# A change to a kernel

A Trainium2 kernel in Tile for eight cores. Each change is traced through the code before it is run; then its result is given, and at the end why.

## The inputs

From the reference program:

~~~python
D_MODEL = 1024
BATCH = 1
SEQ = 512
DEPTH = 1
HEAD_DIM = 64
DIFF_HEADS = 8
DIFF_VDIM = 2 * HEAD_DIM
NSA_HEADS = 16
NSA_GROUPS = 4
NSA_HPG = NSA_HEADS // NSA_GROUPS
CMP_BLOCK = 32
CMP_STRIDE = 16
CMP_HIDDEN = 256
SEL_BLOCK = 64
SEL_TOP = 16
WINDOW = 512
FORCED_SCORE = 1e4
D_FF = 4 * D_MODEL
ROPE_THETA = 10000.0
EPS = 1e-6
Q_BLOCK = 128
DIFF_QK = DIFF_HEADS * 2 * HEAD_DIM
DIFF_V = DIFF_HEADS * DIFF_VDIM
NSA_Q = NSA_HEADS * HEAD_DIM
NSA_KV = NSA_GROUPS * HEAD_DIM
NSA_GATE = NSA_HEADS * 3
MERGE_GATE = 2 * D_MODEL
COLUMN_SPLITS = (DIFF_QK, DIFF_QK, DIFF_V, NSA_Q, NSA_KV, NSA_KV, NSA_KV, NSA_KV, NSA_KV, NSA_KV, NSA_GATE, MERGE_GATE)
D_IN = DIFF_QK * 2 + DIFF_V + NSA_Q + 6 * NSA_KV + NSA_GATE + MERGE_GATE
kernel_name = "hybrid_diffattn_nsa_gated_block"
~~~

The reference program's inputs, by name, type and shape, before any split over the cores:

~~~text
x: bfloat16 [1, 512, 1024]
ln_mix_g: bfloat16 [1, 1024]
w_in: bfloat16 [1, 1024, 7728]
diff_q_norm_g: bfloat16 [1, 64]
diff_k_norm_g: bfloat16 [1, 64]
diff_lambda_q1: bfloat16 [1, 64]
diff_lambda_k1: bfloat16 [1, 64]
diff_lambda_q2: bfloat16 [1, 64]
diff_lambda_k2: bfloat16 [1, 64]
diff_subln_g: bfloat16 [1, 128]
nsa_q_norm_g: bfloat16 [1, 64]
nsa_k_norm_g: bfloat16 [1, 3, 64]
cmp_pos_k: bfloat16 [1, 32, 64]
cmp_pos_v: bfloat16 [1, 32, 64]
cmp_k_w1: bfloat16 [1, 2048, 256]
cmp_k_w2: bfloat16 [1, 256, 64]
cmp_v_w1: bfloat16 [1, 2048, 256]
cmp_v_w2: bfloat16 [1, 256, 64]
w_proj_diff: bfloat16 [1, 1024, 1024]
w_proj_nsa: bfloat16 [1, 1024, 1024]
w_out: bfloat16 [1, 1024, 1024]
ln_mlp_g: bfloat16 [1, 1024]
w_mlp_up: bfloat16 [1, 1024, 4096]
w_mlp_down: bfloat16 [1, 4096, 1024]
~~~

## The kernel

This version passes the check below.

~~~python
import numpy as np
from concourse import mybir
import concourse.bass as bass
BF = mybir.dt.bfloat16
F16 = mybir.dt.float16
F32 = mybir.dt.float32
ALU = mybir.AluOpType
ACTF = mybir.ActivationFunctionType
AX = mybir.AxisListType
GROUPS = [list(range(8))]
EPS = 1e-6
NEG = -1.0e30
LAMBDA_INIT = 0.2
NT = 4
NBANK = 6
FIN_PE = 3
EVAC_ACT = [[1, 1, 1], [0, 0, 0], [1, 1, 0], [0, 0, 1]]
ORDER = """
f5 g h0 h1 g h2 h1 h2 h1 h0 h1 h2 h3 h2 h1 h0 h3 h2 f30 h1 h3 h0 h2 h1 h2 h1 h3 h2 f7 q10 h0 h3 v20 q10 q10 h0 v20 q10 h3 h0 q10 q10 q20 h0 h3 q10 h3
q00 q20 q10 q20 q20 ci q00 q20 q00 q20 q00 q00 q20 q00 q20 q10 q00 q30 q10 ci q11 q30 q00 ci q00 q30 q11 q20 v00 q00 q11 q30 q20 q31 q30 v00 q30 q11
q11 q30 s10 q31 q11 hd1 q30 s10 q31 q30 s10 q31 q01 q30 hd1 q11 s10 hd1 q11 q31 s10 v01 hd1 q31 q01 hd1 s30 q31 v01 hd1 q11 v01 s30 hd1 v11 v01 q11
dc1 v01 q01 v21 hd1 v11 s30 hd1 q01 hd0 v21 q01 hd1 s30 q31 v21 q01 v11 v21 q31 q01 s30 v31 hd0 q01 q31 q21 dc3 hd0 lam v11 v21 v31 hd0 v11 lam v31
hd0 v31 s00 lam q21 hd0 s20 hd0 s00 v31 q21 hd0 q01 hd0 s00 q21 s20 q01 hd0 s00 gt0 s20 q21 s00 q21 s20 dc0 q21 s20 q21 dc2 s00 gt0 s10 co s10 q21 s00
v30 co q21 s00 co v10 dc0 v30 co gt0 dc0 co s01 dc0 s20 v10 s01 gt0 s10 s01 s12 dc1 s20 s30 dc1 s12 s01 dc1 co s30 dc0 s20 dc1 s12 s01 gt1 dc2 dc1 co
s12 dc2 dc2 dc1 dc0 dc1 s12 dc2 gt0 s30 dc2 s23 gt1 dc3 s03 s23 dc3 dc1 s23 dc2 s03 dc0 s01 s23 dc1 s01 s03 s23 dc3 s01 s03 dc2 s23 s02 dc3 dc0 s23
s03 dc2 s02 dc0 dc3 dc2 s03 gt1 s02 md1 s03 dc0 s02 s03 s22 md1 dc3 gt1 dc3 s22 dc3 s02 md2 dc3 gt1 s22 s21 md2 s22 s02 nc0 s21 s12 s02 s12 s22 s02
md0 s21 nc0 s13 s21 md0 md3 nc0 s21 s13 md3 s12 s13 nc0 s13 s11 nc2 nc0 nc2 s13 nc0 s11 s32 nc0 s11 s13 s32 s11 s13 s11 s32 s13 s11 nc1 s22 s32 s11
s21 nc1 s22 s11 s32 mn0 nc1 s21 mn0 s32 nc1 mn0 nc1 s23 s22 s32 nc1 s21 nc1 s33 nc2 s31 s33 nc2 s32 s33 s31 s33 ot0 s33 nc2 s31 mn1 ot0 nc2 s33 s31
nc2 s33 mn1 s33 ot0 mn1 s31 ot0 ot0 ot0 nc3 s31 ot0 nc3 mn2 s31 ot1 mn2 mn2 s31 ot1 ml0 nc3 ot1 nc3 nc3 nc3 ot2 ml0 nc3 ot1 ml0 ot2 ml0 ot1 ot2 ot1
ot1 mn3 ml0 mn3 mn3 ot2 ml1 ml0 ot2 ml0 ot2 ot2 ot3 ml1 ml2 ml1 ot3 fn0 ot3 fn0 fn0 ot3 ml1 fn0 ml2 ot3 fn0 ot3 fn0 ot3 ml2 ml1 fn0 ml3 ml1 ml1 ml2
ml3 ml3 fn1 ml2 fn1 ml3 ml2 fn1 ml2 fn1 ml3 fn1 fn1 fn1 ml3 ml3 fn2 fn2 fn2 fn2 fn2 fn2 fn3 fn2 fn3 fn3 fn3 fn3
"""
def input_shard_spec():
    a = ("core_a", "core_b", "hbm")
    return {
        "w_mlp_up": (None, None, a),
        "w_mlp_down": (None, a, None),
        "w_proj_diff": (None, None, a),
        "w_proj_nsa": (None, None, a),
        "w_out": (None, None, a),
    }
def _tables():
    half = 32
    inv = (10000.0 ** (-np.arange(half, dtype=np.float32) / half)).astype(np.float32)
    pos = np.arange(512, dtype=np.float32)
    ang = pos[:, None] * inv[None, :]
    c, n = np.cos(ang), np.sin(ang)
    cs = np.stack([np.concatenate([c, c], 1), np.concatenate([-n, n], 1)], 1)
    cs = cs.reshape(4, 128, 2, 64).transpose(1, 0, 2, 3).astype(np.float16).copy()
    cen = np.arange(32, dtype=np.float32) * 16 + 15.5
    angc = cen[:, None] * inv[None, :]
    cc = np.concatenate([np.cos(angc), np.sin(angc)], 1).astype(np.float32)
    return cs, cc
def kernel(tc, ins, outs):
    nc = tc.nc
    V, A, P, T = nc.vector, nc.scalar, nc.gpsimd, nc.tensor
    cs_np, cc_np = _tables()
    cs_d = nc.inline_tensor(cs_np, name="ropecs")
    cc_d = nc.inline_tensor(cc_np, name="ropecc")
    from contextlib import ExitStack
    es = ExitStack()
    with es:
        cst = es.enter_context(tc.sbuf_pool(name="cst", bufs=1))
        wk = es.enter_context(tc.sbuf_pool(name="wk", bufs=4))
        psm = es.enter_context(tc.psum_pool(name="psm", bufs=1))
        def bank(name, tag="A", bufs=NBANK):
            return psm.tile([128, 512], F32, name=name, tag=tag, bufs=bufs)
        def bankT():
            return bank("pT")[:].bitcast(F16).rearrange("p (k n) -> p k n", k=8)
        pid = nc.sync.partition_id()
        grp = pid // 2
        A.preload_act_table_set("natural_log_exp_and_others")
        def bc(src, n):
            return src.broadcast_to([128, n])
        x = cst.tile([128, NT, 1024], BF, name="x")
        xd = ins["x"][0].rearrange("(t p) d -> p t d", p=128)
        grow = cst.tile([1, 1024], BF, name="grow")
        G = cst.tile([128, 8, 64], BF, name="G")
        cs = cst.tile([128, NT, 2, 64], F16, name="cs")
        W = ins["w_in"][0].rearrange("(k p) c -> p k c", p=128)
        wA = [cst.tile([128, 8, 256], BF, name=f"wA{i}") for i in range(2)]
        wV = [cst.tile([128, 8, 128], BF, name="wV0"), cst.tile([128, 8, 134], BF, name="wV1")]
        wC = cst.tile([128, 8, 128], BF, name="wC")
        wG = [cst.tile([128, 8, 128], BF, name=f"wG{i}") for i in range(2)]
        D = nc.sync.dma_start
        DA = nc.scalar.dma_start
        w1 = [cst.tile([128, 16, 256], BF, name=f"w1{i}") for i in range(2)]
        w2 = [cst.tile([128, 2, 64], BF, name=f"w2{i}") for i in range(2)]
        KX = [cst.tile([128, 16, 33], BF, name=f"KX{i}") for i in range(2)]
        pos = cst.tile([16, 2, 128], BF, name="pos")
        gc = cst.tile([32, 64], BF, name="gc")
        cc = cst.tile([32, 64], F32, name="cc")
        lv = cst.tile([128, 4, 64], BF, name="lv")
        slg = cst.tile([128, 1], BF, name="slg")
        wpd = cst.tile([128, 8, 128], BF, name="wpd")
        wpn = cst.tile([128, 8, 128], BF, name="wpn")
        wo = cst.tile([128, 8, 128], BF, name="wo")
        wup = cst.tile([128, 8, 512], BF, name="wup")
        wdn = cst.tile([128, 4, 1024], BF, name="wdn")
        xo = cst.tile([128, NT, 128], BF, name="xo")
        mlgb = cst.tile([128, 128], BF, name="mlgb")
        def lam_vec(i, n):
            D(out=lv[:, i, :], in_=bc(ins[f"diff_lambda_{n}"][0:1, :], 64))
        def cmp_pos(i, sfx):
            D(out=pos[:, i, :], in_=ins[f"cmp_pos_{sfx}"][0].rearrange("(j a) d -> j (a d)", a=2))
        def cmp_w1(i, sfx):
            D(out=w1[i][:], in_=ins[f"cmp_{sfx}_w1"][0].rearrange("(j p) h -> p j h", p=128))
        def cmp_w2(i, sfx):
            D(out=w2[i][:], in_=ins[f"cmp_{sfx}_w2"][0].rearrange("(m p) d -> p m d", p=128))
        D(out=x[:, 0, :], in_=xd[:, 0, :])
        DA(out=grow[:], in_=ins["ln_mix_g"][0:1, :])
        D(out=x[:, 1, :], in_=xd[:, 1, :])
        DA(out=G[:, 0, :], in_=bc(ins["diff_q_norm_g"][0:1, :], 64))
        D(out=x[:, 2, :], in_=xd[:, 2, :])
        D(out=x[:, 3, :], in_=xd[:, 3, :])
        D(out=G[:, 2, :], in_=bc(ins["diff_k_norm_g"][0:1, :], 64))
        D(out=G[:, 4, :], in_=bc(ins["nsa_q_norm_g"][0:1, :], 64))
        D(out=G[:, 6:8, :], in_=ins["nsa_k_norm_g"][0:1, 1:3, :].broadcast_to([128, 2, 64]))
        D(out=cs[:], in_=cs_d[:])
        D(out=wA[0][:, :, 0:128], in_=W[:, :, bass.ds(pid * 128, 128)])
        D(out=wA[0][:, :, 128:256], in_=W[:, :, bass.ds(pid * 128 + 1024, 128)])
        D(out=wV[0][:], in_=W[:, :, bass.ds(pid * 128 + 2048, 128)])
        D(out=wC[:, :, 0:64], in_=W[:, :, bass.ds(grp * 64 + 4096, 64)])
        cmp_pos(0, "k")
        D(out=wC[:, :, 64:128], in_=W[:, :, bass.ds(grp * 64 + 4352, 64)])
        cmp_pos(1, "v")
        D(out=wA[1][:, :, 0:128], in_=W[:, :, bass.ds(pid * 128 + 3072, 128)])
        D(out=wA[1][:, :, 128:192], in_=W[:, :, bass.ds(grp * 64 + 4608, 64)])
        D(out=wA[1][:, :, 192:256], in_=W[:, :, bass.ds(grp * 64 + 5120, 64)])
        lam_vec(0, "q1")
        cmp_w1(0, "k")
        cmp_w2(0, "k")
        cmp_w1(1, "v")
        cmp_w2(1, "v")
        D(out=wV[1][:, :, 0:64], in_=W[:, :, bass.ds(grp * 64 + 4864, 64)])
        D(out=wV[1][:, :, 64:128], in_=W[:, :, bass.ds(grp * 64 + 5376, 64)])
        D(out=wV[1][:, :, 128:134], in_=W[:, :, bass.ds(pid * 6 + 5632, 6)])
        D(out=gc[:], in_=ins["nsa_k_norm_g"][0, 0:1, :].broadcast_to([32, 64]))
        D(out=cc[:], in_=cc_d[:])
        D(out=wG[0][:], in_=W[:, :, bass.ds(pid * 128 + 5680, 128)])
        lam_vec(1, "k1")
        D(out=wG[1][:], in_=W[:, :, bass.ds(pid * 128 + 6704, 128)])
        lam_vec(2, "q2")
        D(out=wpd[:], in_=ins["w_proj_diff"][0].rearrange("(k p) c -> p k c", p=128))
        lam_vec(3, "k2")
        D(out=slg[:], in_=ins["diff_subln_g"].rearrange("o d -> d o"))
        D(out=wpn[:], in_=ins["w_proj_nsa"][0].rearrange("(k p) c -> p k c", p=128))
        D(out=xo[:], in_=xd[:, :, bass.ds(pid * 128, 128)])
        D(out=wo[:], in_=ins["w_out"][0].rearrange("(k p) c -> p k c", p=128))
        D(out=mlgb[:], in_=ins["ln_mlp_g"][:, bass.ds(pid * 128, 128)].broadcast_to([128, 128]))
        D(out=wup[:], in_=ins["w_mlp_up"][0].rearrange("(k p) c -> p k c", p=128))
        D(out=wdn[:], in_=ins["w_mlp_down"][0].rearrange("(k p) c -> p k c", p=128))
        ident = cst.tile([128, 128], F16, name="ident")
        P.memset(ident[:], 1.0)
        P.affine_select(out=ident[:], in_=ident[:], pattern=[[-1, 128]], compare_op=ALU.is_equal, fill=0.0, base=0, channel_multiplier=1)
        ones1 = cst.tile([1, 128], BF, name="ones1")
        V.memset(ones1[:], 1.0)
        epsb = cst.tile([128, 1], F32, name="epsb")
        V.memset(epsb[:], EPS)
        b40 = cst.tile([128, 1], F32, name="b40")
        V.memset(b40[:], 40.0)
        mdiag = cst.tile([128, 128], BF, name="mdiag")
        P.memset(mdiag[:], 0.0)
        P.affine_select(out=mdiag[:], in_=mdiag[:], pattern=[[-1, 128]], compare_op=ALU.is_ge, fill=NEG, base=0, channel_multiplier=1)
        mcmp = cst.tile([128, NT, 31], BF, name="mcmp")
        P.memset(mcmp[:], 0.0)
        P.affine_select(out=mcmp[:], in_=mcmp[:], pattern=[[128, NT], [-16, 31]], compare_op=ALU.is_ge, fill=NEG, base=-31, channel_multiplier=1)
        for i in range(2):
            P.memset(KX[i][:, :, 31:33], 0.0)
        def rsqrt(out, ss, scale, parts=128):
            A.activation(out, ss, ACTF.Ln, scale=scale, bias=epsb[0:parts, :])
            yield
            A.activation(out, out, ACTF.Exp, scale=-0.5)
        gbc = cst.tile([128, 1024], BF, name="gbc")
        def gains():
            pg = [bank("mm"), bank("mm")]
            for h in range(2):
                T.matmul(pg[h][:], ones1[:], grow[:, h * 512:(h + 1) * 512], start=True, stop=True)
            yield
            for h in range(2):
                V.tensor_copy(gbc[:, h * 512:(h + 1) * 512], pg[h][:])
            yield
        for a in (0, 4):
            P.tensor_scalar(G[:, a, :], G[:, a, :], 0.125, None, ALU.mult)
        for a, b in ((1, 0), (3, 2), (5, 4)):
            P.tensor_copy(G[:, a, :], G[:, b, :])
        Gs = cst.tile([128, 8, 64], BF, name="Gs")
        P.tensor_copy(Gs[:, :, 0:32], G[:, :, 32:64])
        P.tensor_copy(Gs[:, :, 32:64], G[:, :, 0:32])
        Ct = [cst.tile([128, 512], F16, name=f"Ct{t}") for t in range(NT)]
        St = [cst.tile([128, 512], F16, name=f"St{t}") for t in range(NT)]
        tabled = [set() for _ in range(NT)]
        def tables(t, h):
            for o, g, i in ((Ct[t], G, 0), (St[t], Gs, 1)):
                P.tensor_tensor(o[:, h * 256:(h + 1) * 256].rearrange("p (g d) -> p g d", d=64), g[:, h * 4:h * 4 + 4],
                                cs[:, t, i, :].unsqueeze(1).broadcast_to([128, 4, 64]), ALU.mult)
        hTs = [cst.tile([128, 4, 512], F16, name=f"hT{i}") for i in range(2)]
        def hT(k, tok=slice(0, 512)):
            return hTs[k // 4][:, k % 4, tok]
        def ht_tile(t):
            sq = wk.tile([128, 1024], BF, name="sqx", bufs=1)
            ss = wk.tile([128, 1], F32, name="ssx")
            A.activation(sq[:], x[:, t, :], ACTF.Square, accum_out=ss[:])
            yield
            rs = wk.tile([128, 1], F32, name="rsx")
            yield from rsqrt(rs[:], ss[:], 1.0 / 1024)
            yield
            xn = wk.tile([128, 1024], F16, name="xn", bufs=2)
            V.tensor_scalar(xn[:], x[:, t, :], rs[:], None, ALU.mult)
            yield
            xg = wk.tile([128, 1024], F16, name="xg", bufs=2)
            V.tensor_tensor(xg[:], xn[:], gbc[:], ALU.mult)
            yield
            pt = [bankT(), bankT()]
            for k in range(8):
                T.transpose(pt[k // 4][:, k % 4, :], xg[:, k * 128:(k + 1) * 128], ident[:])
            yield
            V.tensor_copy(hTs[0][:, :, t * 128:(t + 1) * 128], pt[0][:, 0:4, :])
            yield
            A.copy(hTs[1][:, :, t * 128:(t + 1) * 128], pt[1][:, 0:4, :])
            yield
        qT = [cst.tile([128, 2, 512], F16, name="qT0"), cst.tile([128, 3, 512], F16, name="qT1")]
        v16 = [cst.tile([128, NT, 128], BF, name=f"v{i}") for i in range(2)]
        gates = cst.tile([128, NT, 6], F32, name="gates")
        def qk(t, h):
            tok = slice(t * 128, (t + 1) * 128)
            hs = slice(h * 256, (h + 1) * 256)
            if h not in tabled[t]:
                tabled[t].add(h)
                tables(t, h)
            pa = bank("mm")[:, 0:256]
            for k in range(8):
                T.matmul(pa, hT(k, tok), wA[h][:, k, :], start=k == 0, stop=k == 7)
            yield
            sq = wk.tile([128, 256], F32, name="sqq", bufs=3)
            A.activation(sq[:], pa, ACTF.Square)
            yield
            ss = wk.tile([128, 4], F32, name="ssq", bufs=4)
            V.tensor_reduce(ss[:], sq[:].rearrange("p (g d) -> p g d", d=64), axis=AX.X, op=ALU.add)
            yield
            rq = wk.tile([128, 4], F32, name="rq", bufs=4)
            yield from rsqrt(rq[:], ss[:], 1.0 / 64)
            yield
            qn = wk.tile([128, 256], F16, name="qn", bufs=3)
            V.tensor_tensor(qn[:].rearrange("p (g d) -> p g d", d=64), pa.rearrange("p (g d) -> p g d", d=64),
                            rq[:].unsqueeze(2).broadcast_to([128, 4, 64]), ALU.mult)
            yield
            t1 = wk.tile([128, 256], F16, name="t1", bufs=3)
            t2 = wk.tile([128, 256], F16, name="t2", bufs=3)
            q4 = qn[:].rearrange("p (g h d) -> p g h d", h=2, d=32)
            s4 = St[t][:, hs].rearrange("p (g h d) -> p g h d", h=2, d=32)
            o4 = t2[:].rearrange("p (g h d) -> p g h d", h=2, d=32)
            V.tensor_tensor(o4[:, :, 1, :], q4[:, :, 0, :], s4[:, :, 1, :], ALU.mult)
            V.tensor_tensor(o4[:, :, 0, :], q4[:, :, 1, :], s4[:, :, 0, :], ALU.mult)
            V.tensor_tensor(t1[:], qn[:], Ct[t][:, hs], ALU.mult)
            yield
            rot = wk.tile([128, 256], F16, name="rot", bufs=4)
            V.tensor_tensor(rot[:], t1[:], t2[:], ALU.add)
            yield
            pt = bankT()
            T.transpose(pt[:, 0, :], rot[:, 0:128], ident[:])
            if h == 0:
                T.transpose(pt[:, 1, :], rot[:, 128:256], ident[:])
            else:
                for i in range(2):
                    src = rot[:, 128 + i * 64:192 + i * 64]
                    T.transpose(pt[0:64, 1 + i, :], src, ident[:])
                    T.transpose(pt[64:128, 1 + i, :], src, ident[:])
            yield
            A.copy(qT[h][:, :, tok], pt[:, 0:2 + h, :])
            yield
        def vproj(t, h):
            tok = slice(t * 128, (t + 1) * 128)
            n = 128 + 6 * h
            pb = bank("mm")
            for k in range(8):
                T.matmul(pb[:, 0:n], hT(k, tok), wV[h][:, k, :], start=k == 0, stop=k == 7)
            yield
            A.copy(v16[h][:, t, :], pb[:, 0:128])
            yield
            if h:
                th = wk.tile([128, 6], F32, name="thg")
                V.tensor_scalar(th[:], pb[:, 128:134], -40.0, None, ALU.max)
                yield
                A.activation(th[:], th[:], ACTF.Exp, scale=-1.0)
                yield
                A.activation(gates[:, t, :], th[:], ACTF.Identity, bias=1.0)
                yield
        nlam = cst.tile([128, 1], F32, name="nlam")
        slg8 = cst.tile([128, 1], F32, name="slg8")
        def lam():
            ljunk = cst.tile([128, 64], F32, name="ljunk")
            ls = cst.tile([128, 2], F32, name="ls")
            V.tensor_tensor_reduce(ljunk[:], lv[:, 0, :], lv[:, 1, :], 1.0, 0.0, ALU.mult, ALU.add, ls[:, 0:1])
            V.tensor_tensor_reduce(ljunk[:], lv[:, 2, :], lv[:, 3, :], 1.0, 0.0, ALU.mult, ALU.add, ls[:, 1:2])
            yield
            le = cst.tile([128, 2], F32, name="le")
            A.activation(le[:], ls[:], ACTF.Exp)
            yield
            V.scalar_tensor_tensor(nlam[:], le[:, 1:2], -LAMBDA_INIT, le[:, 0:1], ALU.add, ALU.subtract)
            V.tensor_scalar(slg8[:], slg[:], 1.0 - LAMBDA_INIT, None, ALU.mult)
            yield
        hid = [cst.tile([128, 2, 32], BF, name=f"hid{i}") for i in range(2)]
        vcm = cst.tile([64, 64], BF, name="vcm")
        kcT = cst.tile([128, 32], F16, name="kcT")
        kr = cst.tile([32, 128], F16, name="kr")
        def cmp_in():
            pkv = bank("mm")
            for k in range(8):
                T.matmul(pkv[:], wC[:, k, :], hT(k), start=k == 0, stop=k == 7)
            pp = bank("mm")
            for i in range(2):
                T.matmul(pp[:, i * 16:(i + 1) * 16], pos[:, i, :], ident[0:16, 0:16], start=True, stop=True)
            yield
            for i in range(2):
                V.tensor_copy(KX[i][:, :, 32], pp[:, i * 16:(i + 1) * 16])
            for i in range(2):
                for a in range(2):
                    src = pkv[i * 64:(i + 1) * 64, :].rearrange("p (n j a) -> p a j n", j=8, a=2)
                    V.tensor_copy(KX[i][a * 64:(a + 1) * 64, 0:8, 0:32], src[:, a])
                P.tensor_copy(KX[i][:, 8:16, 0:31], KX[i][:, 0:8, 1:32])
                yield
        def cmp_hid(i):
            ph = bank("mm")
            for m in range(2):
                for j in range(16):
                    T.matmul(ph[:, m * 64:m * 64 + 33], w1[i][:, j, m * 128:(m + 1) * 128], KX[i][:, j, :], start=j == 0, stop=j == 15)
            yield
            phv = ph[:, 0:128].rearrange("p (m n) -> p m n", m=2)
            pbias = wk.tile([128, 2], F32, name="pbias", bufs=2)
            V.tensor_copy(pbias[:], phv[:, :, 32])
            yield
            u = wk.tile([128, 2, 32], F32, name="gu", bufs=2)
            V.tensor_tensor(u[:], phv[:, :, 0:32], pbias[:].unsqueeze(2).broadcast_to([128, 2, 32]), ALU.add)
            yield
            u2 = wk.tile([128, 2, 32], F32, name="gu2", bufs=2)
            V.tensor_tensor(u2[:], u[:], u[:], ALU.mult)
            yield
            V.scalar_tensor_tensor(u2[:], u2[:], 1.0 / 0.044715, u[:], ALU.add, ALU.mult)
            yield
            V.tensor_scalar(u2[:], u2[:], -26.0 / 0.044715, None, ALU.max)
            yield
            th = wk.tile([128, 2, 32], F32, name="gth", bufs=2)
            A.activation(th[:], u2[:], ACTF.Exp, scale=-2 * 0.7978845608028654 * 0.044715)
            yield
            A.activation(th[:], th[:], ACTF.Ln, bias=1.0)
            yield
            A.activation(th[:], th[:], ACTF.Exp, scale=-1.0)
            yield
            V.tensor_tensor(hid[i][:], th[:], u[:], ALU.mult)
            yield
        def cmp_out():
            pc = [bank("mm"), bank("mm")]
            for i in range(2):
                for m in range(2):
                    T.matmul(pc[i][0:32, 0:64], hid[i][:, m, :], w2[i][:, m, :], start=m == 0, stop=m == 1)
            yield
            csq = wk.tile([32, 64], F32, name="csq", bufs=1)
            css = wk.tile([32, 1], F32, name="css", bufs=1)
            A.activation(csq[:], pc[0][0:32, 0:64], ACTF.Square, accum_out=css[:])
            yield
            crs = wk.tile([32, 1], F32, name="crs", bufs=1)
            yield from rsqrt(crs[:], css[:], 1.0 / 64, 32)
            yield
            V.tensor_copy(vcm[0:32, :], pc[1][0:32, 0:64])
            kn = wk.tile([32, 64], F32, name="kn", bufs=1)
            V.scalar_tensor_tensor(kn[:], pc[0][0:32, 0:64], crs[:], gc[:], ALU.mult, ALU.mult)
            ka = wk.tile([32, 64], F32, name="ka", bufs=1)
            kb = wk.tile([32, 64], F32, name="kb", bufs=1)
            c2 = cc[:, 0:32].unsqueeze(1).broadcast_to([32, 2, 32])
            P.tensor_tensor(ka[:].rearrange("p (h d) -> p h d", h=2), kn[:].rearrange("p (h d) -> p h d", h=2), c2, ALU.mult)
            P.tensor_tensor(kb[:, 0:32], kn[:, 32:64], cc[:, 32:64], ALU.mult)
            P.tensor_tensor(kb[:, 32:64], kn[:, 0:32], cc[:, 32:64], ALU.mult)
            krv = kr[:].rearrange("p (d h e) -> p d h e", d=2, h=2)
            bca = lambda a: a.unsqueeze(1).broadcast_to([32, 2, 32])
            P.tensor_tensor(krv[:, :, 0, :], bca(ka[:, 0:32]), bca(kb[:, 0:32]), ALU.subtract)
            P.tensor_tensor(krv[:, :, 1, :], bca(ka[:, 32:64]), bca(kb[:, 32:64]), ALU.add)
            yield
            pt = bankT()
            T.transpose(pt[:, 0, 0:32], kr[:], ident[0:32, 0:32])
            yield
            V.tensor_copy(kcT[:], pt[:, 0, 0:32])
            yield
        sg = [cst.tile([128, 512], F16, name=f"sg{i}") for i in range(2)]
        def gate(i):
            pm = bank("mm")
            for k in range(8):
                T.matmul(pm[:], wG[i][:, k, :], hT(k), start=k == 0, stop=k == 7)
            yield
            e = wk.tile([128, 512], F32, name="ge", bufs=1)
            A.activation(e[:], pm[:], ACTF.Relu, bias=b40[:])
            yield
            A.activation(e[:], e[:], ACTF.Exp, scale=-1.0, bias=b40[:])
            yield
            A.activation(e[:], e[:], ACTF.Ln, bias=1.0)
            yield
            A.activation(sg[i][:], e[:], ACTF.Exp, scale=-1.0)
            yield
        YD = [cst.tile([128, 8, 128], BF, name=f"YD{t}") for t in range(NT)]
        YN = [cst.tile([128, 8, 128], BF, name=f"YN{t}") for t in range(NT)]
        MT = [x[:, t, :].rearrange("p (r c) -> p r c", r=8) for t in range(NT)]
        HT = [cst.tile([128, 8, 128], BF, name=f"HT{t}") for t in range(NT)]
        PR = [w1[t // 2][:].rearrange("p j h -> p (j h)")[:, t % 2 * 1040:t % 2 * 1040 + 1040].rearrange("p (s f) -> p s f", s=8) for t in range(NT)]
        last = []
        def exchange(dst, src, stream, **pattern):
            with tc.issue_after(last[-1]) if last else ExitStack():
                with tc.collective(replica_groups=GROUPS, shared_outs=[dst], sems=1, stream=stream) as c:
                    (recv,) = c.sems
                    inc = c.remote_dma_broadcast_einops(dst, src, remote_sem=recv, **pattern)
                    trigger = c.last_trigger.ins
                    c.wait_inc(recv, inc, acquire=[dst])
            last.append(trigger)
        def allgather(dst, src, stream):
            exchange(dst, src, stream, repeat="R p f -> S p R f")
        def alltoall(dst, src, stream):
            exchange(dst, src, stream, rearrange="R p (S f) -> S p R f")
        ld_ = [cst.tile([128, 2], F32, name=f"ld{t}") for t in range(NT)]
        ln_ = [cst.tile([128, 6], F32, name=f"ln{t}") for t in range(NT)]
        po_ = {}
        def sc(t, pi):
            tok = slice(t * 128, (t + 1) * 128)
            n = (t + 1) * 128 if pi < 3 else 31
            q = qT[min(pi, 1)]
            s = [bank("S"), bank("S")]
            for i in range(2):
                r = slice(i * 64, (i + 1) * 64)
                if pi == 3:
                    k = kcT[r, 0:31]
                else:
                    k = qT[min(pi, 1)][r, max(pi, 1), 0:n]
                T.matmul(s[i][:, 0:n], q[r, 0, tok], k, start=True, stop=False)
            for i in range(2):
                if pi == 3:
                    T.matmul(s[i][:, 0:n], ident[:], mcmp[:, t, :], start=False, stop=True)
                else:
                    T.matmul(s[i][:, t * 128:n], ident[:], mdiag[:], start=False, stop=True)
            yield
            nm = [wk.tile([128, 1], F32, name="nm", bufs=8) for _ in range(2)]
            for i in range(2):
                V.tensor_reduce(nm[i][:], s[i][:, 0:n], axis=AX.X, op=ALU.max, negate=True)
                if pi == 3 and t == 0:
                    V.tensor_scalar(nm[i][:], nm[i][:], 1.0e20, None, ALU.min)
                yield
            p = wk.tile([128, 2, 32], F16, name="pc", bufs=4) if pi == 3 else wk.tile([128, 2, 512], F16, name="p", bufs=4)
            for i in range(2):
                A.activation(p[:, i, 0:n], s[i][:, 0:n], ACTF.Exp, bias=nm[i][:], accum_out=ln_[t][:, 2 * (pi % 3) + i:2 * (pi % 3) + i + 1] if pi else ld_[t][:, i:i + 1])
                yield
            pt = bankT()
            if pi == 3:
                for i in range(2):
                    T.transpose(pt[0:31, i, :], p[:, i, 0:31], ident[:])
                yield
                pcs = wk.tile([31, 2, 128], F16, name="pcs", bufs=4)
                V.tensor_copy(pcs[:], pt[0:31, 0:2, :])
                yield
                if (t, True) not in po_:
                    po_[t, True] = psm.tile([128, 512], F32, name="po", tag="pon", bufs=1)
                for i in range(2):
                    T.matmul(po_[t, True][:, i * 64:(i + 1) * 64], pcs[:, i, :], vcm[0:31, :], start=True, stop=True)
                yield
                return
            m = t + 1
            for i in range(2):
                for kt in range(m):
                    T.transpose(pt[:, i * m + kt, :], p[:, i, kt * 128:(kt + 1) * 128], ident[:])
            yield
            pts = wk.tile([128, 8, 128], F16, name="ptd", bufs=2) if pi == 0 else wk.tile([128, 8, 128], F16, name="ptn", bufs=3)
            if EVAC_ACT[t][pi]:
                A.copy(pts[:, 0:2 * m, :], pt[:, 0:2 * m, :])
            else:
                V.tensor_copy(pts[:, 0:2 * m, :], pt[:, 0:2 * m, :])
            yield
            if (t, pi > 0) not in po_:
                po_[t, pi > 0] = psm.tile([128, 512], F32, name="po", tag="pon" if pi else "pod", bufs=1)
            po = po_[t, pi > 0]
            w = 64 if pi else 128
            for i in range(2):
                o = po[:, pi * 128 + i * w:pi * 128 + (i + 1) * w]
                vs = slice((pi - 1) * 64, pi * 64) if pi else slice(0, 128)
                for kt in range(m):
                    T.matmul(o, pts[:, i * m + kt, :], v16[min(pi, 1)][:, kt, vs], start=kt == 0, stop=kt == t)
            yield
        def dcomb(t):
            l = ld_[t]
            r = wk.tile([128, 2], F32, name="rd")
            V.reciprocal(r[:], l[:])
            yield
            po = po_[t, False]
            d1 = wk.tile([128, 128], F32, name="d1", bufs=2)
            V.tensor_scalar(d1[:], po[:, 0:128], r[:, 0:1], None, ALU.mult)
            yield
            nl = wk.tile([128, 1], F32, name="nl")
            V.tensor_scalar(nl[:], r[:, 1:2], nlam[:], None, ALU.mult)
            yield
            od = wk.tile([128, 128], F32, name="od", bufs=4)
            V.scalar_tensor_tensor(od[:], po[:, 128:256], nl[:], d1[:], ALU.mult, ALU.add)
            yield
            dj = wk.tile([128, 128], F32, name="dj", bufs=1)
            dss = wk.tile([128, 1], F32, name="dss")
            A.activation(dj[:], od[:], ACTF.Square, accum_out=dss[:])
            yield
            drs = wk.tile([128, 1], F32, name="drs")
            yield from rsqrt(drs[:], dss[:], 1.0 / 128)
            yield
            y = wk.tile([128, 128], F16, name="yd")
            V.tensor_scalar(y[:], od[:], drs[:], None, ALU.mult)
            yield
            pt = bankT()
            T.transpose(pt[:, 0, :], y[:], ident[:])
            yield
            yT = wk.tile([128, 128], BF, name="ydT")
            V.tensor_scalar(yT[:], pt[:, 0, :], slg8[:], None, ALU.mult)
            allgather(YD[t][:], yT[:], f"yd{t % 2}")
            yield
        def ncomb(t):
            l = ln_[t]
            gr = wk.tile([128, 3, 2], F32, name="gr")
            gv = gates[:, t, :].rearrange("p (h b) -> p b h", b=3)
            V.scalar_tensor_tensor(gr[:], l[:].rearrange("p (b h) -> p b h", b=3), 1e-30, gv, ALU.max, ALU.mult)
            yield
            V.reciprocal(gr[:], gr[:])
            yield
            po = po_[t, True]
            a3 = wk.tile([128, 3, 128], F16, name="a3", bufs=2)
            V.tensor_tensor(a3[:].rearrange("p b (h d) -> p (b h) d", h=2), po[:, 0:384].rearrange("p (g d) -> p g d", d=64),
                            gr[:].rearrange("p b h -> p (b h)").unsqueeze(2).broadcast_to([128, 6, 64]), ALU.mult)
            yield
            y = wk.tile([128, 128], F16, name="yn")
            V.tensor_tensor(y[:], a3[:, 0, :], a3[:, 1, :], ALU.add)
            yield
            V.tensor_tensor(y[:], y[:], a3[:, 2, :], ALU.add)
            yield
            pt = bankT()
            T.transpose(pt[:, 0, :], y[:], ident[:])
            yield
            yT = wk.tile([128, 128], BF, name="ynT")
            V.tensor_copy(yT[:], pt[:, 0, :])
            allgather(YN[t][:], yT[:], f"yn{t % 2}")
            yield
        xm = [cst.tile([128, 128], F32, name=f"xm{t}") for t in range(NT)]
        prs = [cst.tile([128, 8, 130], BF, name=f"pr{t}") for t in range(NT)]
        aTs = {}
        md_ = {}
        def mix(t, i):
            tok = slice(t * 128, (t + 1) * 128)
            pp = bank("mm")
            w, Y = ((wpd, YD), (wpn, YN))[i]
            for k in range(8):
                T.matmul(pp[:, 0:128], w[:, k, :], Y[t][:, k, :], start=k == 0, stop=k == 7)
            yield
            m = wk.tile([128, 128], F32, name=f"mix{i}", bufs=4 - 2 * i)
            V.tensor_tensor(m[:], pp[:, 0:128], sg[i][:, tok], ALU.mult)
            if i == 0:
                md_[t] = m
            else:
                yield
                mT = wk.tile([128, 128], BF, name="mT")
                V.tensor_tensor(mT[:], md_[t][:], m[:], ALU.add)
                allgather(MT[t], mT[:], f"m{t % 2}")
            yield
        def out(t):
            pr = prs[t]
            pq = bank("mm")
            T.matmul(pq[:, 0:128], ident[:], xo[:, t, :], start=True, stop=False)
            for k in range(8):
                T.matmul(pq[:, 0:128], MT[t][:, k, :], wo[:, k, :], start=False, stop=k == 7)
            yield
            hg = wk.tile([128, 128], F16, name="hg")
            V.tensor_tensor(hg[:], pq[:, 0:128], mlgb[:], ALU.mult)
            yield
            xss = wk.tile([128, 1], F32, name="xss")
            A.copy(xm[t][:], pq[:, 0:128])
            xj = wk.tile([128, 128], F32, name="dj", bufs=1)
            A.activation(xj[:], pq[:, 0:128], ACTF.Square, accum_out=xss[:])
            yield
            pt = bankT()
            T.transpose(pt[:, 0, :], hg[:], ident[:])
            yield
            hgT = wk.tile([128, 128], BF, name="hgT")
            V.tensor_copy(hgT[:], pt[:, 0, :])
            allgather(HT[t][:], hgT[:], f"h{t % 2}")
            yield
            V.tensor_copy(pr[:, :, 128], xss[:].broadcast_to([128, 8]))
            yield
            V.tensor_tensor(pr[:, :, 129], xss[:].broadcast_to([128, 8]), pr[:, :, 128], ALU.subtract)
            yield
        def mlp(t):
            pr = prs[t]
            pu = bank("mm")
            for m in range(4):
                for k in range(8):
                    T.matmul(pu[:, m * 128:(m + 1) * 128], wup[:, k, m * 128:(m + 1) * 128], HT[t][:, k, :], start=k == 0, stop=k == 7)
            yield
            rl = wk.tile([128, 512], BF, name="rl", bufs=2)
            A.activation(rl[:], pu[:], ACTF.Relu)
            yield
            aT = wk.tile([128, 512], BF, name="aT", bufs=2)
            V.tensor_tensor(aT[:], rl[:], rl[:], ALU.mult)
            yield
            pd = [bank("mm"), bank("mm")]
            for h in range(2):
                for m in range(4):
                    T.matmul(pd[h][:], aT[:, m * 128:(m + 1) * 128], wdn[:, m, h * 512:(h + 1) * 512], start=m == 0, stop=m == 3)
                yield
            V.tensor_copy(pr[:, 0:4, 0:128], pd[0][:].rearrange("p (s c) -> p s c", s=4))
            yield
            A.copy(pr[:, 4:8, 0:128], pd[1][:].rearrange("p (s c) -> p s c", s=4))
            alltoall(PR[t], pr[:].rearrange("p s f -> p (s f)"), f"p{t % 2}")
            yield
        def fin(t):
            r2 = wk.tile([128, 1], F32, name="r2")
            if t < FIN_PE:
                q = PR[t]
                f4 = wk.tile([128, 4, 130], F32, name="f4", bufs=1)
                V.tensor_tensor(f4[:], q[:, 0:4, :], q[:, 4:8, :], ALU.add)
                yield
                V.tensor_tensor(f4[:, 0:2, :], f4[:, 0:2, :], f4[:, 2:4, :], ALU.add)
                yield
                pf = f4[:, 0, :]
                V.tensor_tensor(pf, f4[:, 0, :], f4[:, 1, :], ALU.add)
            else:
                pb = bank("mm")
                pf = pb[:, 0:130]
                for k in range(8):
                    T.matmul(pf, ident[:], PR[t][:, k, :], start=k == 0, stop=k == 7)
            yield
            V.tensor_scalar(r2[:], pf[:, 128:129], 1.0 / 1024, EPS, ALU.mult, ALU.add)
            yield
            V.scalar_tensor_tensor(r2[:], pf[:, 129:130], 1.0 / 1024, r2[:], ALU.mult, ALU.add)
            yield
            V.reciprocal(r2[:], r2[:])
            yield
            ot = wk.tile([128, 128], BF, name="ot")
            V.scalar_tensor_tensor(ot[:], pf[:, 0:128], r2[:], xm[t][:], ALU.mult, ALU.add)
            OT = MT[t]
            allgather(OT, ot[:], f"o{t % 2}")
            nc.sync.dma_start(out=outs[0][0, t * 128:(t + 1) * 128, :], in_=OT.rearrange("p r c -> p (r c)"))
            yield
        def warm(n):
            b = bank("warm")
            for _ in range(n):
                T.matmul(b[:, 0:128], ident[:], ident[:], start=True, stop=True)
        chains = {}
        chains.update({"g": gains(), "lam": lam(), "ci": cmp_in(), "co": cmp_out()})
        for i in range(2):
            chains[f"hd{i}"] = cmp_hid(i)
            chains[f"gt{i}"] = gate(i)
        for t in range(NT):
            chains.update({f"h{t}": ht_tile(t), f"dc{t}": dcomb(t), f"nc{t}": ncomb(t), f"md{t}": mix(t, 0), f"mn{t}": mix(t, 1), f"ot{t}": out(t), f"ml{t}": mlp(t), f"fn{t}": fin(t)})
            for h in range(2):
                chains[f"q{t}{h}"] = qk(t, h)
                chains[f"v{t}{h}"] = vproj(t, h)
            for pi in range(4):
                chains[f"s{t}{pi}"] = sc(t, pi)
        E = mybir.EngineType
        with tc.manual_schedule(engines={E.PE, E.Activation, E.DVE}):
            for name in ORDER.split():
                if name[:1] == "f" and name[1:].isdigit():
                    warm(int(name[1:]))
                else:
                    next(chains[name])
~~~

## The check

Each version is built for the chip and then run in the instruction-level simulator with its race detector on. The run must end, and the outputs must be finite and agree with the reference within bounds. A version can fail by a data race, a semaphore race, a deadlock, NaN or inf, wrong values, a read of memory that it has not written, or a refusal by the build. The simulator fills memory that was never written with NaN and refuses most reads of bytes that still belong to an earlier tile. Tile gives a tile its slot at its first write; tiles of one tag take their slots in the order in which the code first writes them, while other ready work may be reordered; a deadlock over slots is found when the kernel is built.

## Change 1, to the kernel above

~~~diff
--- before.py
+++ after.py
@@ -14,21 +14,21 @@
 NT = 4
 NBANK = 6
 FIN_PE = 3
-EVAC_ACT = [[1, 1, 1], [0, 0, 0], [1, 1, 0], [0, 0, 1]]
+EVAC_ACT = [[0, 0, 0], [1, 0, 0], [0, 0, 1], [0, 0, 1]]
 ORDER = """
-f5 g h0 h1 g h2 h1 h2 h1 h0 h1 h2 h3 h2 h1 h0 h3 h2 f30 h1 h3 h0 h2 h1 h2 h1 h3 h2 f7 q10 h0 h3 v20 q10 q10 h0 v20 q10 h3 h0 q10 q10 q20 h0 h3 q10 h3
-q00 q20 q10 q20 q20 ci q00 q20 q00 q20 q00 q00 q20 q00 q20 q10 q00 q30 q10 ci q11 q30 q00 ci q00 q30 q11 q20 v00 q00 q11 q30 q20 q31 q30 v00 q30 q11
-q11 q30 s10 q31 q11 hd1 q30 s10 q31 q30 s10 q31 q01 q30 hd1 q11 s10 hd1 q11 q31 s10 v01 hd1 q31 q01 hd1 s30 q31 v01 hd1 q11 v01 s30 hd1 v11 v01 q11
-dc1 v01 q01 v21 hd1 v11 s30 hd1 q01 hd0 v21 q01 hd1 s30 q31 v21 q01 v11 v21 q31 q01 s30 v31 hd0 q01 q31 q21 dc3 hd0 lam v11 v21 v31 hd0 v11 lam v31
-hd0 v31 s00 lam q21 hd0 s20 hd0 s00 v31 q21 hd0 q01 hd0 s00 q21 s20 q01 hd0 s00 gt0 s20 q21 s00 q21 s20 dc0 q21 s20 q21 dc2 s00 gt0 s10 co s10 q21 s00
-v30 co q21 s00 co v10 dc0 v30 co gt0 dc0 co s01 dc0 s20 v10 s01 gt0 s10 s01 s12 dc1 s20 s30 dc1 s12 s01 dc1 co s30 dc0 s20 dc1 s12 s01 gt1 dc2 dc1 co
-s12 dc2 dc2 dc1 dc0 dc1 s12 dc2 gt0 s30 dc2 s23 gt1 dc3 s03 s23 dc3 dc1 s23 dc2 s03 dc0 s01 s23 dc1 s01 s03 s23 dc3 s01 s03 dc2 s23 s02 dc3 dc0 s23
-s03 dc2 s02 dc0 dc3 dc2 s03 gt1 s02 md1 s03 dc0 s02 s03 s22 md1 dc3 gt1 dc3 s22 dc3 s02 md2 dc3 gt1 s22 s21 md2 s22 s02 nc0 s21 s12 s02 s12 s22 s02
-md0 s21 nc0 s13 s21 md0 md3 nc0 s21 s13 md3 s12 s13 nc0 s13 s11 nc2 nc0 nc2 s13 nc0 s11 s32 nc0 s11 s13 s32 s11 s13 s11 s32 s13 s11 nc1 s22 s32 s11
-s21 nc1 s22 s11 s32 mn0 nc1 s21 mn0 s32 nc1 mn0 nc1 s23 s22 s32 nc1 s21 nc1 s33 nc2 s31 s33 nc2 s32 s33 s31 s33 ot0 s33 nc2 s31 mn1 ot0 nc2 s33 s31
-nc2 s33 mn1 s33 ot0 mn1 s31 ot0 ot0 ot0 nc3 s31 ot0 nc3 mn2 s31 ot1 mn2 mn2 s31 ot1 ml0 nc3 ot1 nc3 nc3 nc3 ot2 ml0 nc3 ot1 ml0 ot2 ml0 ot1 ot2 ot1
-ot1 mn3 ml0 mn3 mn3 ot2 ml1 ml0 ot2 ml0 ot2 ot2 ot3 ml1 ml2 ml1 ot3 fn0 ot3 fn0 fn0 ot3 ml1 fn0 ml2 ot3 fn0 ot3 fn0 ot3 ml2 ml1 fn0 ml3 ml1 ml1 ml2
-ml3 ml3 fn1 ml2 fn1 ml3 ml2 fn1 ml2 fn1 ml3 fn1 fn1 fn1 ml3 ml3 fn2 fn2 fn2 fn2 fn2 fn2 fn3 fn2 fn3 fn3 fn3 fn3
+h0 h1 h0 h1 h0 h2 h0 f36 h0 h1 h2 h0 h2 h1 h0 h2 f5 h1 h2 h1 v00 h2 h1 h2 f5 v10 q00 v00 v10 h3 v20 q00 q10 h3 q00 v20 h3 q00 h3 q00 q20 q00 q10 q10
+q00 q10 h3 q20 q10 q00 q20 q00 q10 q00 q11 q20 h3 q20 q10 h3 s00 q20 q01 s00 q11 q10 s00 q11 s00 ci q20 q11 s00 q20 q11 q01 dc0 q11 q01 q11 q01 q01
+s00 ci q10 q20 q10 q20 q30 s00 q11 ci q11 q30 q01 s10 q11 q30 s00 q31 s10 q30 dc0 q30 s10 q30 s10 hd1 q01 q31 q30 s10 q31 v01 q30 q31 dc1 s10 hd1 q01
+v01 q30 q31 hd1 s10 v31 v01 q31 hd1 v01 q31 q30 v11 v01 v31 hd1 s30 q31 v11 hd1 v31 v11 hd1 q31 v31 s30 v11 hd1 v21 v31 q31 s30 gt0 v11 v21 hd1 hd1
+s30 v21 lam v21 lam s30 lam dc0 s20 dc0 v21 gt0 dc3 s10 s20 q01 dc0 gt1 dc1 gt0 s20 dc0 dc1 s20 dc1 dc0 dc1 dc0 s20 dc0 q21 dc0 dc1 dc2 gt0 dc1 q01
+s20 dc1 gt0 s30 s20 q21 dc1 hd0 s30 gt1 dc1 q21 gt1 s01 hd0 q21 hd0 s20 gt1 s01 hd0 s12 s01 hd0 q21 s01 dc2 v30 s12 gt1 q21 s12 s01 q21 v30 s02 s12
+hd0 s01 dc2 md0 q21 hd0 s12 s01 s02 s01 md1 dc2 hd0 s02 hd0 md0 dc2 q21 md1 s02 s30 hd0 dc2 s02 co dc3 co s02 dc3 q21 s12 dc3 co s02 dc3 s12 s02 s11
+co dc2 dc3 co s11 dc3 s21 dc3 s11 dc3 dc3 s11 s21 dc2 co s11 s21 dc2 s11 co dc2 s21 s11 s03 md3 s03 s21 s03 s23 md3 s03 s21 s23 s03 s23 md2 s21 s23
+s03 s23 nc0 md2 s03 s23 s13 nc0 s23 s03 s22 s13 nc0 s13 s22 s12 s13 s11 nc0 s13 s22 s13 s32 nc1 s13 s22 nc1 nc0 s13 s32 nc0 s22 nc1 s33 nc0 s22 nc1
+s33 s32 s23 s21 s22 nc1 nc2 s33 nc1 s32 nc2 s22 nc1 nc2 mn0 s33 s32 nc2 mn0 nc2 mn0 s33 nc2 s31 nc2 mn1 s31 s32 mn1 s31 ot0 s32 mn1 s33 ot0 mn2 s33
+s31 s32 mn2 s33 ot0 mn2 s31 ot0 ot1 ot0 ot0 nc3 ot0 s31 ot1 nc3 ot1 s31 ot2 ot1 s31 ot2 ml0 ot1 ot2 nc3 ot1 nc3 ot1 nc3 nc3 ot2 ml0 ml1 nc3 ot2 ot2
+ml0 ot2 mn3 ml1 ml2 mn3 ml1 mn3 ml0 ml2 ml2 ot3 ml2 ot3 ot3 ot3 ml2 ot3 ot3 ot3 ml0 ml2 ml2 ml3 ml0 ml0 fn2 ml1 ml3 fn2 ml3 ml1 fn2 fn2 fn2 fn2 fn2
+ml3 ml1 fn0 ml1 ml3 fn0 fn0 ml3 fn0 ml3 fn0 fn0 fn0 fn1 fn1 fn1 fn3 fn1 fn1 fn1 fn3 fn1 fn3 fn3 fn3
 """
 def input_shard_spec():
     a = ("core_a", "core_b", "hbm")
@@ -74,7 +74,7 @@
             return src.broadcast_to([128, n])
         x = cst.tile([128, NT, 1024], BF, name="x")
         xd = ins["x"][0].rearrange("(t p) d -> p t d", p=128)
-        grow = cst.tile([1, 1024], BF, name="grow")
+        gT = cst.tile([128, 8], BF, name="gT")
         G = cst.tile([128, 8, 64], BF, name="G")
         cs = cst.tile([128, NT, 2, 64], F16, name="cs")
         W = ins["w_in"][0].rearrange("(k p) c -> p k c", p=128)
@@ -108,18 +108,18 @@
         def cmp_w2(i, sfx):
             D(out=w2[i][:], in_=ins[f"cmp_{sfx}_w2"][0].rearrange("(m p) d -> p m d", p=128))
         D(out=x[:, 0, :], in_=xd[:, 0, :])
-        DA(out=grow[:], in_=ins["ln_mix_g"][0:1, :])
+        DA(out=gT[:], in_=ins["ln_mix_g"].rearrange("o (k p) -> p (o k)", p=128))
         D(out=x[:, 1, :], in_=xd[:, 1, :])
         DA(out=G[:, 0, :], in_=bc(ins["diff_q_norm_g"][0:1, :], 64))
         D(out=x[:, 2, :], in_=xd[:, 2, :])
-        D(out=x[:, 3, :], in_=xd[:, 3, :])
         D(out=G[:, 2, :], in_=bc(ins["diff_k_norm_g"][0:1, :], 64))
         D(out=G[:, 4, :], in_=bc(ins["nsa_q_norm_g"][0:1, :], 64))
         D(out=G[:, 6:8, :], in_=ins["nsa_k_norm_g"][0:1, 1:3, :].broadcast_to([128, 2, 64]))
         D(out=cs[:], in_=cs_d[:])
+        D(out=wV[0][:], in_=W[:, :, bass.ds(pid * 128 + 2048, 128)])
         D(out=wA[0][:, :, 0:128], in_=W[:, :, bass.ds(pid * 128, 128)])
         D(out=wA[0][:, :, 128:256], in_=W[:, :, bass.ds(pid * 128 + 1024, 128)])
-        D(out=wV[0][:], in_=W[:, :, bass.ds(pid * 128 + 2048, 128)])
+        D(out=x[:, 3, :], in_=xd[:, 3, :])
         D(out=wC[:, :, 0:64], in_=W[:, :, bass.ds(grp * 64 + 4096, 64)])
         cmp_pos(0, "k")
         D(out=wC[:, :, 64:128], in_=W[:, :, bass.ds(grp * 64 + 4352, 64)])
@@ -153,8 +153,6 @@
         ident = cst.tile([128, 128], F16, name="ident")
         P.memset(ident[:], 1.0)
         P.affine_select(out=ident[:], in_=ident[:], pattern=[[-1, 128]], compare_op=ALU.is_equal, fill=0.0, base=0, channel_multiplier=1)
-        ones1 = cst.tile([1, 128], BF, name="ones1")
-        V.memset(ones1[:], 1.0)
         epsb = cst.tile([128, 1], F32, name="epsb")
         V.memset(epsb[:], EPS)
         b40 = cst.tile([128, 1], F32, name="b40")
@@ -171,15 +169,8 @@
             A.activation(out, ss, ACTF.Ln, scale=scale, bias=epsb[0:parts, :])
             yield
             A.activation(out, out, ACTF.Exp, scale=-0.5)
-        gbc = cst.tile([128, 1024], BF, name="gbc")
-        def gains():
-            pg = [bank("mm"), bank("mm")]
-            for h in range(2):
-                T.matmul(pg[h][:], ones1[:], grow[:, h * 512:(h + 1) * 512], start=True, stop=True)
-            yield
-            for h in range(2):
-                V.tensor_copy(gbc[:, h * 512:(h + 1) * 512], pg[h][:])
-            yield
+        gTf = cst.tile([128, 8], F32, name="gTf")
+        P.tensor_copy(gTf[:], gT[:])
         for a in (0, 4):
             P.tensor_scalar(G[:, a, :], G[:, a, :], 0.125, None, ALU.mult)
         for a, b in ((1, 0), (3, 2), (5, 4)):
@@ -208,16 +199,15 @@
             xn = wk.tile([128, 1024], F16, name="xn", bufs=2)
             V.tensor_scalar(xn[:], x[:, t, :], rs[:], None, ALU.mult)
             yield
-            xg = wk.tile([128, 1024], F16, name="xg", bufs=2)
-            V.tensor_tensor(xg[:], xn[:], gbc[:], ALU.mult)
-            yield
             pt = [bankT(), bankT()]
             for k in range(8):
-                T.transpose(pt[k // 4][:, k % 4, :], xg[:, k * 128:(k + 1) * 128], ident[:])
-            yield
-            V.tensor_copy(hTs[0][:, :, t * 128:(t + 1) * 128], pt[0][:, 0:4, :])
-            yield
-            A.copy(hTs[1][:, :, t * 128:(t + 1) * 128], pt[1][:, 0:4, :])
+                T.transpose(pt[k // 4][:, k % 4, :], xn[:, k * 128:(k + 1) * 128], ident[:])
+            yield
+            tok = slice(t * 128, (t + 1) * 128)
+            V.tensor_tensor(hTs[0][:, :, tok], pt[0][:, 0:4, :], gTf[:, 0:4].unsqueeze(2).broadcast_to([128, 4, 128]), ALU.mult)
+            yield
+            for k in range(4):
+                A.activation(hTs[1][:, k, tok], pt[1][:, k, :], ACTF.Copy, scale=gTf[:, 4 + k:5 + k])
             yield
         qT = [cst.tile([128, 2, 512], F16, name="qT0"), cst.tile([128, 3, 512], F16, name="qT1")]
         v16 = [cst.tile([128, NT, 128], BF, name=f"v{i}") for i in range(2)]
@@ -591,10 +581,10 @@
                 for k in range(8):
                     T.matmul(pu[:, m * 128:(m + 1) * 128], wup[:, k, m * 128:(m + 1) * 128], HT[t][:, k, :], start=k == 0, stop=k == 7)
             yield
-            rl = wk.tile([128, 512], BF, name="rl", bufs=2)
+            rl = wk.tile([128, 512], BF, name="rl", bufs=4)
             A.activation(rl[:], pu[:], ACTF.Relu)
             yield
-            aT = wk.tile([128, 512], BF, name="aT", bufs=2)
+            aT = wk.tile([128, 512], BF, name="aT", bufs=4)
             V.tensor_tensor(aT[:], rl[:], rl[:], ALU.mult)
             yield
             pd = [bank("mm"), bank("mm")]
@@ -641,7 +631,7 @@
             for _ in range(n):
                 T.matmul(b[:, 0:128], ident[:], ident[:], start=True, stop=True)
         chains = {}
-        chains.update({"g": gains(), "lam": lam(), "ci": cmp_in(), "co": cmp_out()})
+        chains.update({"lam": lam(), "ci": cmp_in(), "co": cmp_out()})
         for i in range(2):
             chains[f"hd{i}"] = cmp_hid(i)
             chains[f"gt{i}"] = gate(i)
~~~

### Trace

1. The hunks in order. `EVAC_ACT` swaps which engine copies `pt` to `pts`. `ORDER` is rewritten whole (PE, Activation, DVE order; tags "A", "pod", "pon", the `wk` tags). `grow` [1,1024] becomes `gT` [128,8], loaded by a rearranged DMA. `x[:, 3, :]` and `wV[0]` loads move on the sync queue. `ones1`, `gbc`, `gains` go; `gTf` [128,8] F32 comes from a Pool copy. `ht_tile` loses `xg`, transposes `xn`, and applies the gain at evacuation. `rl` and `aT` go from 2 to 4 buffers. The `"g"` chain leaves `chains`.

2. New names. `gT` is written by `DA(out=gT[:], ...)`, `gTf` by `P.tensor_copy(gTf[:], gT[:])`, both before any chain runs, so Tile orders later reads. Element (p,k) is gain k*128+p, and `xn[:, k*128:...]` transposed puts feature k*128+p on partition p. `hTs[0]` takes `gTf[:, 0:4]`, `hTs[1]` takes `4 + k`: the right columns. No printed line reads `grow`, `gbc` or `ones1` any more, and the new `ORDER` holds no bare `g`.

3. Operands. The DVE product has one PSUM input (`pt[0]`, F16) and one SBUF input, F32 with step 0; the Trainium skill's PSUM page permits one PSUM tensor input and narrow PSUM reads. The output is SBUF. The four Activation calls use `ACTF.Copy` with a [128,1] scale; the ScalarE page states scale may be a per-partition pointer. The `gT` DMA has a last dim of step 128: the DMA page says such a pattern lowers to one descriptor per element, so 1024 in all; slow, not wrong. Shapes agree at [128,8].

4. Space. Freed per partition: 2048 + 256 + 2048 + 2*2048 = 8448 bytes. Added: four slots of 1024 plus two tiny tiles. The total falls.

5. Step counts. `ht_tile` now yields 7 times. h0 reaches its 7th at `h1 h0 h2 f5`; v00's first call comes later. h1 and h2 finish before the second `f5` and `v10`; h3 finishes before `s00`, and `ci` (which reads all tokens) starts after that. Is any reader of `hT` early? `q20`, `v20` start after h2's 7th. None is.

6. Readers of `qT`. `qk` has 10 steps. q00's 10th precedes `s00`; q10's precedes `s10`; q30's precedes `s30`, with q20 done too. q01's 10th closes row 5, before `s01` in row 6; q11 is done before `s12`; q21's 10th is in row 7, `s21` in row 8; q31 ends in row 4. Closed.

7. Banks, tag "A", 6 slots: can a seventh be live? In row 1, h1 and h2 hold 4 after both transposes; `h1`(6) leaves 3, `v00` makes 4. Row 2: q10, q20 and h3's pair make 4, q00's transpose 5, then 3 after q10(6) and q00(10). At `ci` the live set is q11, q01, one S bank, `pkv`, `pp`: 5. Row 3: q01, `pkv`, s00's `pt`, q10's and q20's `pt` peak at 5.

8. Middle. Row 4 peaks at 5 (q31, hd1, v01, s10 `pt`, q30 `pt`). Row 6: gt1, q21, s30 `pt`, dc1 `pt`, hd0 are 5; later q21, s01 pair, s12 pair are 5. Row 7: s12's second bank, s02 pair, s01 `pt`, md0 are 5. Row 8: s21 pair, `co`'s `pt`, dc2 `pt`, s11 `pt` are 5. Row 9: s32 pair, s33 pair, s22 `pt` are 5 after nc0(7). Row 10: again 5. The tail holds at most 4. Six slots suffice.

9. The single "pod" slot. s00(8) writes it; dc0(4) reads it last, then s10(8). dc1(4) comes before s20(8) in row 6; dc2(4) in row 7 comes before s30(8). The tile order 0,1,2,3 never needs two. `ld_` is read by `dc3`(1) in row 5 after s30(5). `nlam` is ready: `lam`'s third step directly precedes dc0(3).

10. The single "pon" slot, the likeliest place for a cycle. t=0: s01(8), s02(8), s03(8), then nc0(3); only then s12(8), s11(8), s13(8), and nc1(3) follows in row 9. Row 10 opens with s23(8), s21(8), then s22(8), then nc2(3). s32(8), s33(8), s31(8) come in row 11 before nc3(3). Each group is complete before its reader.

11. `ptn` has 3 buffers. s12(7), s11(7), s21(7) fill all three before nc0(3). Does a fourth copy come before one is freed? The next is s22(7) in row 10, after s12(8), s11(8) and s21(8). `ptd`: s20 and s30 hold 2, s00 and s10 already released. `ge` has 1: gt1(2) follows gt0(5) in row 6. `pcs` and `pc` have 4 for four tiles in all. The slots hold.

12. Compression chain. hd1 has 10 calls by the end of row 4, hd0's 10th is in row 7, then `co`(1). `kcT` is written at co(7), before s03(1). `vcm` is written at co(5). KX is written in ci(2), ci(3), before hd1(1).

13. Exchanges. md_t is issued after dc_t(10), mn_t after nc_t(7), ot_t after mn_t(3), ml_t after ot_t(5), in the printed order for t=0..3 (mn3 follows nc3(7), ot3 follows mn3(3)). ml2's `alltoall` now precedes ml0's, and fn2 precedes fn0, fn1 and fn3. Could stream `p0` cross? All cores run one program, so both ends see ml2 then ml0; each `PR[t]` is a distinct region, and its old reader, `cmp_hid`, ended long before. `MT[2]` is last read by ot2(1).

14. Tail. ml0, ml1, ml2, ml3 each get 7 calls, all before their own `fn`. `f4` has one buffer: fn2's seven calls end before fn0 starts, and fn0's end before fn1. fn0 to fn2 get 7 each, fn3 gets 5. With ml0, ml1 and ml2 overlapping, `rl` and `aT` hold at most 4 live tiles, which the raised count covers.

15. `EVAC_ACT` change: either engine reads whole F16 slots of its own bank into SBUF; Tile serializes same-bank pairs of two engines within one tile, so no collision arises.

16. Forecast: no fault was found on the traced lines. The riskiest access is the per-partition gain on Activation, `scale=gTf[:, 4 + k:5 + k]` with `ACTF.Copy`, closed by the pointer-scale form and the Pool copy before it; in the schedule it is "pon", closed by nc0(3) standing before s12(8). A residual doubt is the build's view of the element-wise `gT` DMA. The version is expected to pass.

Verdict before the run: it passes the check (chance of passing: 85 in 100).

### Result

The version passed the check.

## Why change 1 passed

A near version deadlocked:

~~~text
concourse.bass_interp.DeadlockException: Deadlock detected!
Tile aT_1806 (needed by I-1807, InstTensorTensor from kernel.py::588) is waiting for a slot of tag 'aT' (without tag= or offset=, a tile's tag is its name) of pool 'wk' (bufs=2); all of that tag's slots are held by aT_1741, aT_1790.
If the tiles on a line above must be live at the same time, raise bufs= for their tag or give some of them another tag.
Core 0, ins I-1820, InstMatmult from kernel.py::593 deadlocked waiting for instruction I-1807, InstTensorTensor from kernel.py::588 to complete in instruction I-1820
[cut]
~~~

From that version to this one (the hunks that bear on the fault; 2 others are left out):

~~~diff
--- before.py
+++ after.py
@@ -582,8 +582,8 @@
                     T.matmul(pu[:, m * 128:(m + 1) * 128], wup[:, k, m * 128:(m + 1) * 128], HT[t][:, k, :], start=k == 0, stop=k == 7)
             yield
-            rl = wk.tile([128, 512], BF, name="rl", bufs=2)
+            rl = wk.tile([128, 512], BF, name="rl", bufs=4)
             A.activation(rl[:], pu[:], ACTF.Relu)
             yield
-            aT = wk.tile([128, 512], BF, name="aT", bufs=2)
+            aT = wk.tile([128, 512], BF, name="aT", bufs=4)
             V.tensor_tensor(aT[:], rl[:], rl[:], ALU.mult)
             yield
~~~

The place most likely to break is the `aT` tag in `mlp`. Recounting `ORDER`: `aT` is written at a chain's third call and last read at its fifth, the second half of the `wdn` matmuls. ml0(3), ml1(3) and ml2(3) all come before ml0(5), and ml2(4) and ml2(5) stand ahead of ml0(5) and ml1(4) on PE. So three `aT` tiles are live at once; ml3(3) comes after ml0(5) and ml2(5), so three is the peak. `bufs=4` on `aT` gives each of the four tiles its own slot.

The near version has `bufs=2`. Its `ORDER` is not printed, but the numbers in its message fit the same order of `ml` calls. Its message says `aT_1806` waits while `aT_1741` and `aT_1790` hold both slots, and that matmul I-1820 waits for I-1807, the `aT` product. Tiles and instructions appear to share one count there (tile 1806, product I-1807). In the printed order ml1's `aT` comes 49 after ml0's, as 1790 comes after 1741, and ml2(4)'s first matmul comes 13 after ml2's product, as I-1820 comes after I-1807. So the waiting tile is ml2's, and ml0's and ml1's tiles are the holders. The matmuls that would free a slot stand behind ml2(4) on PE, so the wait closes on itself. The rule, that a new tile waits until a slot of its tag is released, comes from the message.

The kernel before the change also had `bufs=2`; there ml0(5) precedes ml1(3), and at most two tiles are live.

`rl` holds one live tile in this order, so its raise is not what decides.

On a chip. No chip run of this version is shown, and a pass in the simulator leaves that open.

The trace in hindsight. The forecast was right. Step 14 decided it: it saw ml0, ml1 and ml2 overlap and matched that against the raised count. It gave only the loose bound "at most 4 live tiles" and did not trace the slots; recounted, `aT` peaks at 3 and `rl` at 1. Step 10 is false in "Row 10 opens with s23(8), s21(8)": the row opens with s33(2), s32(3), and those two follow. Step 13 is false in "`MT[2]` is last read by ot2(1)": fn2's output `dma_start` reads the same bytes later as `OT`; ot2(1) is the last read before fn2's gather rewrites them. Neither changes its conclusion. The result settles step 16's doubt whether the build accepts the element-wise `gT` load.

To carry over. When a hand-written order interleaves chains that share a pool tag, count the tiles of that tag between each first write and last read, and check whether the freeing instruction stands behind the waiting one on an in-order engine.
